# A change to a kernel

A Trainium2 kernel in raw Bass. Each change is traced through the code before it is run; then its result is given, and at the end why.

## The inputs

From the reference program:

~~~python
D_MODEL = 1024
BATCH = 1
SEQ = 512
DEPTH = 1
GRID_W = 64
CTX_LEN = 256
N_HEADS_NA = 8
HEAD_DIM_NA = 64
WIN_H = 8
WIN_W = 16
NA_QCOLS = 16
NA_KCOLS = 32
N_HEADS_MLA = 8
MLA_Q_RANK = 768
MLA_KV_RANK = 256
MLA_NOPE_DIM = 64
MLA_ROPE_DIM = 32
MLA_V_DIM = 64
D_FF = 2816
ROPE_BASE = 10000.0
RMS_EPS = 1e-6
ATTN_QBLOCK = 128
N_MOD = 9
HALF_STEP = 0.5
NA_WIDTH = N_HEADS_NA * HEAD_DIM_NA
MLA_QK_DIM = MLA_NOPE_DIM + MLA_ROPE_DIM
IN_SPLITS = (NA_WIDTH, 2 * NA_WIDTH, 3 * NA_WIDTH, 3 * NA_WIDTH + MLA_Q_RANK,
             3 * NA_WIDTH + MLA_Q_RANK + MLA_KV_RANK,
             3 * NA_WIDTH + MLA_Q_RANK + MLA_KV_RANK + MLA_ROPE_DIM)
IN_COLS = IN_SPLITS[-1] + 2 * D_MODEL
PLE_DIM = 256
ML_HEADS = 4
ML_DQK = 128
ML_DV = 256
ML_CONV = 4
ML_CHUNK = 64
SW_Q_HEADS = 16
SW_KV_HEADS = 4
SW_HEAD_DIM = 64
SW_WINDOW = 128
D_FF_2 = 4 * D_MODEL
EPS = 1e-6
ML_QK_W = ML_HEADS * ML_DQK
ML_V_W = ML_HEADS * ML_DV
SW_Q_W = SW_Q_HEADS * SW_HEAD_DIM
def setup_inputs(seed=0):
    out = dict(first_inputs(seed))
    for name, value in second_inputs(seed + 1).items():
        if name != "x":
            out[name + "_2"] = value
    return out
def setup_inputs(seed=0):
    import zlib
    import numpy as np
    out = dict(_drawn_inputs(seed))
    spreads = {}
    factors = {'norm_g': 4.601,
     'b_gate': 3.954,
     'g_q_lora': 8.0,
     'g_kv_lora': 8.0,
     'rpb': 8.0,
     'mlstm_norm_g_2': 4.099,
     'sinks_2': 36.306,
     'norm_ple_g_2': 35.088}
    for name, (base, spread) in spreads.items():
        noise = np.random.default_rng([zlib.crc32(name.encode()), seed]).standard_normal(out[name].shape)
        drawn = base * np.exp(spread * noise) if base else spread * noise
        out[name] = jnp.asarray(drawn.astype(out[name].dtype))
    for name, factor in factors.items():
        out[name] = (out[name] * factor).astype(out[name].dtype)
    return out
~~~

## The kernel

This version passes the check below. Parts that the changes do not touch are left out, as marked.

~~~python
from contextlib import ExitStack
import numpy as np
import concourse.bass as bass
from concourse import mybir
F32 = mybir.dt.float32
ALU = mybir.AluOpType
ACT = mybir.ActivationFunctionType
AX = mybir.AxisListType
P = 128
D = 1024
KC = D // P
S = 512
CTX = 256
T = S + CTX
# ... lines 15 to 17 left out
GRID_W, GRID_H = 64, 8
N_BLK, Q_COLS, K_COLS, WIN_W = 4, 16, 32, 16
K_START = [min(max(j * Q_COLS - WIN_W // 2, 0), GRID_W - K_COLS) for j in range(N_BLK)]
NA_HEADS, NA_D = 8, 64
ML_Q_RANK, ML_KV_RANK, NOPE, ROPE, V_D = 768, 256, 64, 32, 64
QK_D = NOPE + ROPE
QR, KVR = ML_Q_RANK // P, ML_KV_RANK // P
FF = 2816 // P
FF2 = 4 * D // P
RPB_H, RPB_W = 15, 31
BIAS_W = K_COLS + Q_COLS
X_HEADS, X_DK, X_DV = 4, 128, 256
SW_HEADS, SW_KV, SW_D, SW_W = 16, 4, 64, 128
RING = 4
UNIT = 16 * P
# ... lines 33 to 48 stand in the diff
        out[name] = at
        at += n
    return out, at
PARAM, N_PARAM = _places([("b_ada", 2 * N_MOD * KC), ("norm_g", 2 * 6 * KC), ("b_gate", 2 * KC), ("g_q", QR),
# ... lines 53 to 56 left out
LAT = [(0, S, 0)]
# ... lines 58 to 61 left out
def build(nc, xT, cB, w_ada, params, consts, weights, rpb, pT, out):
    with ExitStack() as ctx:
        def sb(name, n):
            return ctx.enter_context(nc.sbuf_tensor(name, [P, n], F32))
        def sem(name):
            return ctx.enter_context(nc.semaphore(name))
        def view(t, at, a, b):
            return t[:, at:at + a * b].rearrange("p (a b) -> p a b", a=a)
        bank = ctx.enter_context(nc.psum_tensor("banks", [P, 8, 512], F32))
        x_t = sb("residual", KC * T)
        h_t = sb("normed", KC * T)
        big = sb("big", 20736)
        ring = sb("weight_ring", RING * UNIT)
        sq_t = sb("scratch_a", 2 * T)
        tmp_t = sb("scratch_b", 2 * T)
# ... lines 77 to 79 left out
        bias_t = sb("rpb_rows", NA_HEADS * GRID_H * BIAS_W)
# ... lines 81 to 87 left out
        X = view(x_t, 0, KC, T)
        H = view(h_t, 0, KC, T)
# ... lines 90 to 102 left out
        def con(name, i, n, rows=P):
            return cst[0:rows, CONST[name] + i:CONST[name] + i + n]
        ident, ones = con("ident", 0, P), con("ones", 0, P)
        eps = par("eps")
        HID = view(big, 0, FF, T)
        QA = view(big, 0, 4, S)
        KA = view(big, 2048, 4, T)
        VA = view(big, 5120, 4, N_BLK * 256 + CTX)
        CQ = view(big, 10240, QR, S)
        CKV = view(big, 13312, KVR, T)
        KR = big[:, 14848:14848 + T]
        VN = view(big, 15616, 10, 512)
        KM = view(big, 2048, NA_HEADS, T)
        OM = view(big, 8192, 4, S)
        QM = view(big, 15616, NA_HEADS, S)
# ... lines 118 to 124 stand in the diff
        KS = view(big, 12288, SW_KV, S)
        VS = view(big, 14336, 4, 256)
        YA = view(big, 15360, 8, S)
        MR2 = view(big, 0, KC, S)
# ... lines 129 to 131 left out
        landed = [sem(f"weights_landed_{i}") for i in range(RING)]
        unit_begun = sem("unit_begun")
        inputs_landed, rpb_landed, stored = sem("inputs_landed"), sem("rpb_landed"), sem("output_stored")
        N_LOADS = 4
        dve_c = sem("dve_chain")
        def stages(count, name, *signals):
            shared = {s: sem(f"{name}_{s}") for s in signals}
            return [dict(shared, base=i * KC, turn=i) for i in range(count)]
        def st(name, *signals):
# ... lines 141 to 153 stand in the diff
        amla = st("att_mla", "s", "max", "exp", "norm", "t", "tc", "pv", "oc")
        asw = st("att_sw", "s", "biased", "max", "exp", "norm", "t", "tc", "pv", "oc")
        lora = st("lora", "sq", "sq_used", "root", "normed")
        gen = st("mla_gen", "kr", "kr_roped", "q", "qc", "rot", "q_roped", "k", "kc", "v", "vc")
        mrg1, mrg2 = stages(2, "merge", "done", "gate", "free")
        ple = st("ple", "done", "gate", "free")
        conv = st("conv", "raw", "mixed", "ready")
        prj2 = st("proj2", "done", "act", "dve")
# ... lines 162 to 167 stand in the diff
        def q_blocks(b):
            dst = QA[:, b, :].rearrange("p (j r c) -> p r j c", j=N_BLK, r=GRID_H)
            return dst, bank[:, 2 * (b % 3), :].rearrange("p (r j c) -> p r j c", r=GRID_H, j=N_BLK)
        def v_blocks(b):
            s = b % 3
            pairs = [(VA[:, b - 8, j * 256:(j + 1) * 256].rearrange("p (r w) -> p r w", w=K_COLS),
                      grid_cols(bank[:, 2 * s, :], K_START[j])) for j in range(N_BLK)]
            return pairs + [(VA[:, b - 8, N_BLK * 256:], bank[:, 2 * s + 1, 0:CTX])]
# ... lines 176 to 181 stand in the diff
        @block.sync
        def _(sp):
            def load(n, i, floats):
                if n + (0 if isinstance(i, int) else RING) >= RING:
                    sp.wait_ge(unit_begun, i * RING + (n - RING + 2))
                src = weights[n + RING * i] if isinstance(i, int) else \
                    weights[bass.ds(i * RING + n, 1)].rearrange("o p f -> p (o f)")
                sp.dma_start(slot(n, 0, floats), src[:, 0:floats]).then_inc(landed[n % RING], 16)
            sp.wait_ge(ada["landed2"], 16)
            for name, count, floats in UNITS:
                n, whole = BASE[name], 0
                if count // RING >= 2:
                    whole = count // RING
                    first = 1 if n < RING else 0
                    for j in range(RING * first):
                        load(n + j, 0, floats)
                    def body(i):
                        for j in range(RING):
                            load(n + j, i, floats)
                    rounds(sp, first, whole, body)
                for j in range(whole * RING, count):
                    load(n + j, 0, floats)
            for k in range(0, KC, 2):
                sp.wait_ge(nfin["ready"], 2 * KC + k + 2)
                sp.dma_start(out.rearrange("(k p) t -> p k t", p=P)[:, k:k + 2, :],
                             H[:, k:k + 2, 0:S]).then_inc(stored, 16)
            sp.wait_ge(stored, 16 * KC // 2)
        @block.tensor
        def _(pe):
            def begin(n, i=0):
                pe.wait_ge(landed[n % RING], i * 16 + 16 * (n // RING + 1))
            def mm(o, w, r, start, stop, first=False):
                ins = nc.tensor.matmul(o, w, r, start=start, stop=stop)
                if first:
                    ins.then_inc(unit_begun, 1)
                return ins
# ... lines 218 to 237 left out
            def out_chunks(g, free, n, i, o0, tiles, rhs, parts, per_unit, sums=None, peel=False):
                unit = -1
                for j in range(2):
                    if not (peel):
                        pe.wait_ge(free, o0 + (g["base"] + j - 1))
                    for t in range(tiles):
                        at = j * tiles + t
# ... lines 245 to 252 left out
                    if sums and not (peel and j == 0):
                        sg, banks = sums
                        pe.wait_ge(sg["sq"], o0 + (sg["base"] + j))
                        for (a, b, _), q in zip(parts, banks):
# ... lines 257 to 262 stand in the diff
                if units == RING:
                    rounds(pe, 1, KC // 2, lambda i: out_chunks(g, free, BASE[name], i, 2 * i, tiles, rhs, parts,
                                                                per_unit, sums))
                else:
                    for i in range(1, KC // 2):
                        out_chunks(g, free, BASE[name] + units * i, 0, 2 * i, tiles, rhs, parts, per_unit, sums)
                sg, banks = sums
                sum_squares(sg, KC - 1, parts, banks).then_inc(sg["sq_used"], 1)
# ... lines 271 to 313 left out
            def up_rounds(g, name, parts, ready):
                def body(i, first=False, count=RING, f0=0):
                    for j in range(count):
                        if not (first and j < 2):
                            pe.wait_ge(g["free"], RING * i + (f0 + j - 1))
                        swiglu_up(g, BASE[name] + f0 + j, i, j % 2, parts, ready, first and j == 0)
                body(0, first=True)
                rounds(pe, 1, FF // RING, body)
                body(0, count=FF % RING, f0=FF // RING * RING)
                pe.wait_ge(g["free"], FF)
# ... lines 324 to 448 left out
                      mla_values, 2, (4, 5), 2, 4)
            pe.wait_ge(amla["oc"], NA_HEADS)
            merged(mrg1, "merge1", 4, QA, OM)
# ... lines 452 to 459 stand in the diff
                if b % 2 == 0:
                    begin(n)
                if b >= 4:
                    pe.wait_ge(conv["mixed"], b - 3)
                for k in range(KC):
                    if b == 0:
                        pe.wait_ge(nmix["ready"], k + 1)
# ... lines 467 to 507 left out
            def sw_values(u):
                pair, blk = u // 4, u % 4
                at = 0
# ... lines 511 to 520 left out
            def og_chunk(b):
                at = 4 + b if b < 2 else 7
# ... lines 523 to 540 left out
            for h in range(X_HEADS):
# ... lines 542 to 567 left out
                for v in range(2):
                    pe.wait_ge(ml["sq"], 2 * h + v + 1)
                    last = nc.tensor.matmul(bank[:, 0, :], ones, SQ5[:, v, :], start=(v == 0), stop=(v == 1))
                last.then_inc(ml["ssq"], 1)
                for b in OG_IN[h][1:]:
                    og_chunk(b)
            pe.wait_ge(ml["root"], X_HEADS)
            pe.wait_ge(og["act"], 8)
# ... lines 576 to 598 stand in the diff
                s = o % 2
                begin(n)
                if o >= 2:
                    pe.wait_ge(ple["free"], o - 1)
                for k in range(KC):
                    if o == 0:
                        pe.wait_ge(nple["ready"], nple["base"] + k + 1)
# ... lines 606 to 614 left out
        def _(act):
# ... lines 616 to 621 left out
            def norm_squares(g, width, per_chunk):
                for k in range(KC):
                    if per_chunk:
                        act.wait_ge(g["xnew"], g["base"] + per_chunk * (k + 1))
                    if k >= 2:
                        act.wait_ge(g["sq_used"], g["base"] + k - 1)
                    A(SQ[:, k % 2, 0:width], X[:, k, 0:width], ACT.Square).then_inc(g["sq"], 1)
            def root(g, parts, banks, signal, features):
                for (a, b, _), n in zip(parts, banks):
                    A(rs[:, a:b], bank[:, n, 0:b - a], ACT.Sqrt, bias=eps, scale=1.0 / features).then_inc(signal, 1)
            def norm(g, parts, shift):
                act.wait_ge(g["sq_used"], g["base"] + KC)
                root(g, parts, (6, 5), g["root"], D)
                if shift is not None:
                    for k in range(KC):
                        for c, (a, b, col) in enumerate(parts):
                            act.wait_ge(g["scaled"], len(parts) * k + c + 1)
                            if shift == 0:
                                act.wait_ge(ada["got"], k + 2)
                            A(H[:, k, a:b], H[:, k, a:b], ACT.Identity,
                              bias=MODS[:, shift * KC + k, col:col + 1]).then_inc(g["ready"], 1)
            def post_norm(g, prev, parts):
                act.wait_ge(prev["sq_used"], prev["base"] + KC)
                root(g, parts, (4, 5), g["y_root"], D)
                norm_squares(g, parts[-1][1], len(parts))
            def swiglu(g, f, j, parts, peeled):
                act.wait_ge(g["done"], f + 1)
                if not peeled:
                    act.wait_ge(g["free"], f - 1)
                A(TMP[:, j, 0:S], bank[:, 3 * j, :], ACT.Silu).then_inc(g["act"], 1)
                if len(parts) == 2:
                    A(TMP[:, j, S:T], bank[:, 3 * j + 2, 0:CTX], ACT.Silu).then_inc(g["act"], 1)
            def down_out(g, o, j, parts, peeled):
# ... lines 655 to 660 left out
                for a, b, c in parts:
                    dst = H[:, o, a:b] if isinstance(o, int) else \
# ... lines 663 to 665 left out
            def down(g, parts):
                def body(i, peeled=False):
                    for j in range(2):
# ... lines 669 to 674 stand in the diff
                    act.wait_ge(g["done"], g["base"] + o + 1)
                    if o >= 2:
                        act.wait_ge(g["free"], g["base"] + o - 1)
                    for q, dst in ((0, SQ5), (1, TMP5)):
                        b = par("b_gate", q * KC + o) if bias else 0.0
                        A(dst[:, s, :], bank[:, 4 * s + q, :], ACT.Sigmoid, bias=b).then_inc(g["gate"], 1)
# ... lines 681 to 713 left out
            def proj_out(b):
# ... lines 715 to 722 left out
                dst = KR[0:m, :] if b == 20 else (KA if b < 8 else CKV)[:, b % 4 if b < 12 else b - 18, :]
# ... lines 724 to 762 left out
            def mla_exp(u):
                s = u % 2
                A(PM[:, u % 3, :], bank[:, 2 * s:2 * s + 2, :].rearrange("p a b -> p (a b)")[:, 0:T], ACT.Exp,
                  bias=stat_col(u, 0), accum_out=stat_col(u, 2)).then_inc(amla["exp"], 1)
            attention(amla, NA_HEADS * 4, mla_exp, lambda u: [384, 384],
                      lambda u, q, w: TMP[:, u % 2, q * w:(q + 1) * w], (4, 5))
            act.wait_ge(amla["pv"], NA_HEADS * 4)
            merge_gates(mrg1, True)
            act.wait_ge(mrg1["free"], KC)
# ... lines 772 to 785 stand in the diff
                A(QK[:, b, :], TMP5[:, b % 2, :], ACT.Silu).then_inc(conv["ready"], 1)
            for b in range(0, 20, 2):
                act.wait_ge(prj2["done"], b + 1)
                if b < 8:
                    A(VX[:, 0:2, (b // 2) * 256:(b // 2 + 1) * 256],
                      bank[:, b % 4, :].rearrange("p (t n) -> p t n", t=2), ACT.Copy).then_inc(prj2["act"], 1)
# ... lines 792 to 849 left out
                A(OG[b], OG[b], ACT.Sigmoid).then_inc(og["gate"], 1)
            act.wait_ge(ml["head"], X_HEADS)
            merge_gates(mrg2, False)
# ... lines 853 to 867 stand in the diff
                    if o >= 2:
                        act.wait_ge(nfin["xnew"], nfin["base"] + o - 1)
                    A(TMP5[:, o % 2, :], bank[:, 2 * (o % 2), :], ACT.Sigmoid).then_inc(ple["gate"], 1)
                if o >= 1:
                    k = o - 1
                    act.wait_ge(nfin["xnew"], nfin["base"] + k + 1)
# ... lines 874 to 878 left out
        def _(dve):
            V = nc.vector
            chain = [0]
            def link(ins):
                chain[0] += 1
                ins.then_inc(dve_c, 1)
                dve.wait_ge(dve_c, chain[0])
            def mark(ins):
                chain[0] += 1
                ins.then_inc(dve_c, 1)
                return chain[0]
            def norm(g, parts, scale, shifted):
                dve.wait_ge(g["root"], g["turn"] + len(parts))
                width = parts[-1][1]
                link(V.reciprocal(rs[:, 0:width], rs[:, 0:width]))
                for k in range(KC):
                    for a, b, col in parts:
                        V.scalar_tensor_tensor(H[:, k, a:b], X[:, k, a:b], scale(k, col), rs[:, a:b], ALU.mult,
                                               ALU.mult).then_inc(g["scaled"] if shifted else g["ready"], 1)
            def post_norm(g, parts, gate_row):
# ... lines 899 to 933 left out
            def ada_add(m, n, acc):
                if isinstance(m, int):
                    dst, bias = mods_t[:, m:m + n], par("b_ada", m, n)
                else:
                    dst, bias = mods_t[:, bass.ds(m, n)], prm[:, bass.ds(m + PARAM["b_ada"], n)]
# ... lines 939 to 946 left out
            def product(g, f, j, parts):
                def hid(a, b):
                    return HID[:, f, a:b] if isinstance(f, int) else \
                        HID[:, bass.ds(f, 1), a:b].rearrange("p o t -> p (o t)")
                n = len(parts)
                dve.wait_ge(g["act"], n * f + 1)
                if n == 2:
                    V.tensor_tensor(hid(0, S), TMP[:, j, 0:S], bank[:, 3 * j + 1, :], ALU.mult)
                    dve.wait_ge(g["act"], n * f + 2)
                    V.tensor_tensor(hid(S, T), TMP[:, j, S:T], bank[:, 3 * j + 2, CTX:2 * CTX],
# ... lines 957 to 962 stand in the diff
                V.tensor_tensor(x, x, bank[:, 2 * j, :], ALU.add).then_inc(g["xnew"], 1)
            def residual_adds(g, done):
                def body(i):
                    for j in range(2):
                        residual_add(g, done, 2 * i + j, j)
                rounds(dve, 0, KC // 2, body)
# ... lines 969 to 975 left out
                    V.tensor_tensor(dst[:, o, :], SQ5[:, s, :], TMP5[:, s, :], ALU.add).then_inc(g["free"], 1)
# ... lines 977 to 1026 left out
            for b in range(1, 21, 2):
                dve.wait_ge(proj["done"], b + 1)
                s = b % 3
                if b < 4:
                    dst, src = q_blocks(b)
# ... lines 1032 to 1038 left out
                else:
                    dst = (KA if b < 8 else CKV)[:, b % 4 if b < 12 else b - 18, :]
# ... lines 1041 to 1045 left out
            def na_maxima(u):
                dve.wait_ge(ana["bias"], u + 1)
                ins = V.tensor_tensor(bank[:, NA_S[u % 3], 0:256], bank[:, NA_S[u % 3], 0:256],
# ... lines 1049 to 1059 left out
            def na_take(h):
                e = NA_D * (h % 2)
                dst = QA[e:e + NA_D, h // 2, :].rearrange("p (r j c) -> p j r c", r=GRID_H, j=N_BLK)
# ... lines 1063 to 1095 left out
            def mla_maxima(u):
                s = u % 2
                V.tensor_reduce(stat_col(u, 0), bank[:, 2 * s:2 * s + 2, :].rearrange("p a b -> p (a b)")[:, 0:T],
                                AX.X, ALU.max, negate=True).then_inc(amla["max"], 1)
            def mla_take(h):
                e = V_D * (h % 2)
                return V.tensor_copy(OM[e:e + V_D, h // 2, :], bank[e:e + V_D, 6 + h % 2, :])
            attention(amla, NA_HEADS * 4, mla_maxima, plain_normalise(amla, PM, T), 4, mla_take)
            merge(mrg1, MR1)
# ... lines 1105 to 1115 stand in the diff
                dve.wait_ge(conv["raw"], b + 1)
                if b >= 2:
                    dve.wait_ge(conv["ready"], b - 1)
                acc = TMP5[:, b % 2, :]
                link(V.tensor_scalar(acc, bank[:, b % 4, :], par("conv", 4 * b + 3), None, ALU.mult))
                for back in range(1, 4):
                    ins = V.scalar_tensor_tensor(acc[:, back:S], bank[:, b % 4, 0:S - back],
# ... lines 1123 to 1148 left out
            def sw_maxima(u):
                s, pair, lo = u % 2, u // 4, (P if u % 4 == 0 else 0)
                rows = bank[:, 2 * s:2 * s + 2, lo:256]
# ... lines 1152 to 1179 left out
            V.tensor_tensor(ROWS[0:4, 4, :], ROWS[0:4, 3, :], ROWS[0:4, 5, :], ALU.add).then_inc(gate["rows"], 1)
            dve.wait_ge(gate["cols"], 1)
            V.tensor_copy(ACOL, bank[:, 7, 0:16].rearrange("p (c h) -> p c h", c=4)).then_inc(gate["ready"], 1)
            for h in range(X_HEADS):
# ... lines 1184 to 1209 left out
                for v in range(2):
                    ins = V.scalar_tensor_tensor(YA[:, 2 * h + v, :], YA[:, 2 * h + v, :], par("mlstm_g", 2 * h + v),
# ... lines 1212 to 1215 left out
            for b in range(8):
                dve.wait_ge(og["gate"], b + 1)
                if b == 0:
                    dve.wait_ge(ml["head"], X_HEADS)
                V.tensor_tensor(YA[:, b, :], YA[:, b, :], OG[b], ALU.mult).then_inc(og["free"], 1)
# ... lines 1221 to 1233 stand in the diff
                dve.wait_ge(ple["gate"], o + 1)
                V.tensor_tensor(TMP5[:, s, :], TMP5[:, s, :], bank[:, 2 * s + 1, :], ALU.mult).then_inc(ple["free"], 1)
                dve.wait_ge(ple["free"], o + 1)
                V.tensor_tensor(X[:, o, 0:S], X[:, o, 0:S], TMP5[:, s, :], ALU.add).then_inc(nfin["xnew"], 1)
            norm(nfin, LAT, plain("final_g"), False)
        @block.gpsimd
        def _(pool):
            for k in range(0, 2 * KC, 4):
                at = (k + KC) % (2 * KC)
# ... lines 1243 to 1257 left out
            for u in range(NA_HEADS * N_BLK):
                h, j = u // N_BLK, u % N_BLK
                if u >= 2:
                    pool.wait_ge(ana["biased"], u - 1)
                at = K_START[j] - Q_COLS * j + Q_COLS
# ... lines 1263 to 1270 stand in the diff
def _cols(v):
    return v.reshape(-1, P).T
def _weights(i):
    out = np.zeros((N_UNITS, P, UNIT), np.float32)
    def put(name, units):
        units = units.reshape(units.shape[0], P, -1)
        out[BASE[name]:BASE[name] + len(units), :, 0:units.shape[2]] = units
    def paired(w):
        t = _tiles(w).reshape(w.shape[1] // P, P, -1)
        return t.reshape(-1, 2, P, t.shape[2]).transpose(0, 2, 1, 3)
    put("up1", np.stack([_tiles(i["ffn1_w1"][0]), _tiles(i["ffn1_w3"][0])], 2).reshape(FF, P, -1))
    def down(w):
        return _tiles(w).reshape(KC, P, 2, -1).transpose(0, 2, 1, 3).reshape(2 * KC, P, -1)
# ... lines 1284 to 1291 left out
    put("ukv_v", _tiles(ukv[:, :, 1].reshape(ML_KV_RANK, 512), 512))
    gates = _tiles(w_in[:, 2592:])
    def with_branches(g, a, b):
        both = [np.concatenate([g[q * KC:(q + 1) * KC], _tiles(w)], 2) for q, w in ((0, a), (1, b))]
# ... lines 1296 to 1303 stand in the diff
    put("o_m", paired(w2[:, 2048:3072]))
    between = np.zeros((D, 28), np.float32)
    put("if_m", _tiles(np.concatenate([w2[:, 3072:3076], between, w2[:, 3076:3080]], 1), 36))
    put("q_sw", paired(w2[:, 3080:4104]))
    put("k_sw", paired(w2[:, 4104:4360]))
# ... lines 1309 to 1316 stand in the diff
    p = np.zeros((P, N_PARAM), np.float32)
    def put(name, a):
        p[0:a.shape[0], PARAM[name]:PARAM[name] + a.shape[1]] = a
# ... lines 1320 to 1335 left out
def _consts():
    c = np.zeros((P, N_CONST), np.float32)
    def put(name, a):
        c[0:a.shape[0], CONST[name]:CONST[name] + a.shape[1]] = a
# ... lines 1340 to 1346 left out
    for axis, pos in ((0, tok // GRID_W), (1, tok % GRID_W)):
        at = NOPE + axis * 2 * half
# ... lines 1349 to 1370 left out
def _rpb_rows(rpb):
    pad = np.pad(rpb, ((0, 0), (0, 0), (Q_COLS, Q_COLS + 1)))
    out = np.zeros((GRID_H, Q_COLS, NA_HEADS, GRID_H, BIAS_W), np.float32)
    for r in range(GRID_H):
        for c in range(Q_COLS):
            at = WIN_W - 1 - c
# ... lines 1377 to 1399 left out
~~~

## The check

Each version is built for the chip and then run in the instruction-level simulator with its race detector on. The run must end, and the outputs must be finite and agree with the reference within bounds. A version can fail by a data race, a semaphore race, a deadlock, NaN or inf, wrong values, a read of memory that it has not written, or a refusal by the build. The simulator fills memory that was never written with NaN and refuses most reads of bytes that still belong to an earlier tile.

## Change 1, to the kernel above

~~~diff
--- before.py
+++ after.py
@@ -33,16 +33,44 @@
 UNITS = [
     ("up1", FF, UNIT), ("down1", 16, 11 * P),
     ("proj", 10, UNIT), ("kr", 1, KC * QK_D), ("uq", 4, 2 * QR * QK_D), ("ukv_k", 1, NA_HEADS * KVR * NOPE),
-    ("ukv_v", 1, KVR * 512), ("merge1", 16, 12 * P), ("out1", 4, UNIT), ("up2", FF, UNIT), ("down2", 16, 11 * P),
+    ("ukv_v", 1, KVR * 512), ("merge1", 16, 12 * P), ("out1", 4, UNIT),
+    ("up2a", 16, UNIT), ("down2a", 4, UNIT), ("up2b", 6, UNIT), ("down2b", 4, UNIT), ("down2c", 4, 12 * P),
     ("qk_m", 4, UNIT), ("v_m", 4, UNIT), ("q_sw", 4, UNIT), ("k_sw", 1, UNIT), ("v_sw", 1, UNIT),
-    ("if_m", 1, KC * 36), ("o_m", 4, UNIT), ("merge2", 16, UNIT), ("out2", 4, UNIT), ("up3", 16, UNIT),
-    ("down3", 16, UNIT), ("ple", 8, 10 * P),
+    ("if_m", 1, KC * 36), ("o_m", 4, UNIT), ("merge2", 16, UNIT), ("out2", 4, UNIT),
+    ("up3a", 8, UNIT), ("down3a", 4, UNIT), ("up3b", 4, UNIT), ("down3b", 4, UNIT), ("up3c", 4, UNIT),
+    ("down3c", 8, UNIT), ("ple", 8, 10 * P),
 ]
 BASE, _n = {}, 0
 for _name, _count, _floats in UNITS:
     BASE[_name] = _n
     _n += _count
 N_UNITS = _n
+HALF = S // 2
+PHASE = 8
+UP2 = [BASE["up2a"] + f if f < 16 else BASE["up2b"] + f - 16 for f in range(FF)]
+UP3 = [BASE["up3a"] + j if j < 8 else BASE["up3b"] + j - 8 if j < 12 else BASE["up3c"] + j - 12 for j in range(16)]
+DOWN2 = [BASE["down2a"], BASE["down2b"], BASE["down2c"]]
+DOWN3 = [BASE["down3a"], BASE["down3b"], BASE["down3c"], BASE["down3c"] + 4]
+FFN2 = [("up", 0, 8), ("up", 8, 16), ("down", 0, 4), ("up", 16, 22), ("down", 1, 4), ("down", 2, 3)]
+FFN3 = [("up", 0, 4), ("up", 4, 8), ("down", 0, 4), ("up", 8, 12), ("down", 1, 4), ("up", 12, 16), ("down", 2, 4),
+        ("down", 3, 4)]
+V_FFN2, V_FFN3 = 0, FF + 12
+V_UP2 = [0, 8, 20]
+V_DOWN2 = [16, 26, 30]
+V_UP3 = [34, 38, 46, 54]
+V_DOWN3 = [42, 50, 58, 62]
+V_END = 66
+def unit_of(v):
+    for name, starts, units, per in (("UP2", V_UP2, UP2, 8), ("UP3", V_UP3, UP3, 4)):
+        for i, at in enumerate(starts):
+            if at <= v < at + per and per * i + v - at < len(units):
+                return units[per * i + v - at], 4
+    for starts, units in ((V_DOWN2, DOWN2), (V_DOWN3, DOWN3)):
+        for i, at in enumerate(starts):
+            if at <= v < at + 4:
+                return units[i] + v - at, 3 if (units is DOWN2 and i == 2) else 4
+def copied_upto(v):
+    return sum(1 for u in range(v + 1) if not any(at <= u < at + 4 for at in V_DOWN2[1:] + V_DOWN3))
 def _places(columns):
     at, out = 0, {}
     for name, n in columns:
@@ -118,7 +146,14 @@
         VM = view(big, 10240, 6, 512)
         PM = view(big, 13312, 3, T)
         MR1 = view(big, 2048, KC, S)
-        HID2 = view(big, 0, FF2, S)
+        HR = [view(big, 0, PHASE, S), view(big, 4096, PHASE, S)]
+        HT = view(big, 8192, 4, 4 * HALF)
+        TH = view(big, 12288, 4, 4 * HALF)
+        SUMS = [big[:, 16384:18432], big[:, 18432:20480]]
+        Y1, Y2 = H[:, :, S:S + HALF], X[:, :, S:S + HALF]
+        SQA, SQB = sq_t[:, 0:2 * S], tmp_t[:, 0:2 * S]
+        def tmps(s):
+            return [bias_t[:, (5 * s + i) * HALF:(5 * s + i + 1) * HALF] for i in range(5)]
         QK = view(big, 0, 8, S)
         VX = view(big, 4096, 4, 1024)
         QS = view(big, 8192, 8, S)
@@ -141,13 +176,14 @@
             return stages(1, name, *signals)[0]
         ada = st("ada", "c_landed", "silu", "landed0", "landed1", "landed2", "landed3", "pair_landed0", "pair_landed1", "done", "got")
         p_landed = sem("p_landed")
-        up1, up2, up3 = (st(f"up{i}", "done", "act", "free") for i in (1, 2, 3))
-        down1, out1, down2 = stages(3, "sublayer", "done", "free", "sq", "sq_used")
-        out2, down3 = stages(2, "add", "done")
+        up1 = st("up1", "done", "act", "free")
+        down1, out1 = stages(2, "sublayer", "done", "free", "sq", "sq_used")
+        out2 = st("add", "done")
         n0 = st("norm_0", "sq", "sq_used", "root", "scaled", "ready")
         na, nb = (st(f"norm_{n}", "y_root", "xnew", "sq", "sq_used", "root", "scaled", "ready") for n in ("a", "b"))
         nmix = st("norm_mix", "y_root", "xnew", "sq", "sq_used", "root", "ready")
-        nmlp, nple, nfin = stages(3, "norm_late", "xnew", "sq", "sq_used", "root", "ready")
+        nmlp, nfin = stages(2, "norm_late", "xnew", "sq", "sq_used", "root", "ready")
+        nple = st("norm_ple", "root", "ready")
         proj = st("proj", "done", "act", "dve")
         vt = st("vt", "done", "act", "dve")
         ana = st("att_na", "s", "bias", "biased", "max", "exp", "norm", "t", "tc", "pv", "oc")
@@ -162,6 +198,10 @@
         gate = st("gates", "pre", "exp", "lf", "soft", "rows", "cols", "ready")
         ml = st("mlstm", "bcast", "minus_m", "diag", "e", "s", "w", "used", "acc", "floor", "num", "sq", "ssq", "root", "head")
         og = st("ogate", "done", "act", "gate", "free")
+        sums, sums_c, prod = sem("weight_sums"), sem("weight_sums_chain"), sem("fast_products")
+        snap, c11, took = sem("first_copied"), sem("c11_taken"), sem("products_taken")
+        silued, hid, hts = sem("second_gate"), sem("hidden_done"), sem("row_sums")
+        sq2, sq3 = stages(2, "squares", "done", "added", "used")
         block = ctx.enter_context(nc.Block())
         def grid_cols(rows, first):
             return rows.rearrange("p (r w) -> p r w", w=GRID_W)[:, :, first:first + K_COLS]
@@ -176,6 +216,8 @@
         def slot(n, at=0, k=UNIT):
             base = (n % RING) * UNIT + at
             return ring[:, base:base + k]
+        def zones(v):
+            return [bank[:, 3 * (v % 2) + i, 0:HALF] for i in range(3)]
         def rounds(eng, lo, hi, body):
             with eng.Fori(lo, hi) as i:
                 body(i)
@@ -257,6 +299,63 @@
                             last = nc.tensor.matmul(bank[:, q, 0:b - a], ones, SQ[:, 1 - j, a:b],
                                                     start=(peel and j == 1), stop=False)
                         last.then_inc(sg["sq_used"], 1)
+            def fast(v, rows, t, rows_sem=None, rows_at=0, t_at=None):
+                n, kp = unit_of(v)
+                za, zb, zc = zones(v)
+                a = [slot(n, i * kp * P, kp * P) for i in range(4)]
+                w = [SUMS[v % 2][:, i * kp * P:(i + 1) * kp * P] for i in range(4)]
+                def product(z, stationary, moving, opens):
+                    for p in range(kp):
+                        last = nc.tensor.matmul(z, stationary[:, p * P:(p + 1) * P], moving[:, p, :],
+                                                start=opens and p == 0, stop=p == kp - 1, skip_group_check=True)
+                    return last.then_inc(prod, 1)
+                def raw(j, l):
+                    return rows[:, j * kp:(j + 1) * kp, l * HALF:(l + 1) * HALF]
+                def total(i):
+                    return t[:, i, 0:kp * HALF].rearrange("p (k t) -> p k t", k=kp)
+                begin(n)
+                if v >= 2:
+                    pe.wait_ge(c11, copied_upto(v - 2))
+                    pe.wait_ge(took, 5 * (v - 1))
+                for p in range(kp):
+                    if rows_sem is not None:
+                        pe.wait_ge(rows_sem, rows_at + p)
+                    last = mm(za, a[0][:, p * P:(p + 1) * P], raw(0, 0)[:, p, :], p == 0, p == kp - 1, p == 0)
+                last.then_inc(prod, 1)
+                pe.wait_ge(sums, v + 1)
+                if t_at is not None:
+                    pe.wait_ge(hts, t_at + 2)
+                product(zb, w[1], total(1), True)
+                product(zc, w[0], total(0), True)
+                if t_at is not None:
+                    pe.wait_ge(hts, t_at + 3)
+                pe.wait_ge(took, 5 * v + 1)
+                product(zb, w[2], total(2), False)
+                pe.wait_ge(snap, v + 1)
+                product(za, a[1], raw(1, 0), False)
+                if t_at is not None:
+                    pe.wait_ge(hts, t_at + 4)
+                pe.wait_ge(took, 5 * v + 2)
+                product(zb, a[3], total(3), False)
+                pe.wait_ge(took, 5 * v + 3)
+                product(zc, w[3], raw(1, 1), False)
+            def fast_up(vs, normed=None, t_at=None):
+                for v in vs:
+                    if normed is not None and v == vs[0]:
+                        fast(v, H, TH, normed["ready"], normed["base"] + 1, t_at)
+                    else:
+                        fast(v, H, TH)
+            def fast_down(v0, i, t, hidden, t_at):
+                pe.wait_ge(hid, hidden)
+                for v in range(v0, v0 + 4):
+                    fast(v, HR[i % 2], t, t_at=t_at if v == v0 else None)
+            def squares_total(g):
+                pe.wait_ge(g["added"], 2 * g["turn"] + 2)
+                nc.tensor.matmul(bank[:, 6, :], ones, SQA[:, 0:S], start=True, stop=False)
+                nc.tensor.matmul(bank[:, 6, :], ones, SQA[:, S:2 * S], start=False, stop=False)
+                pe.wait_ge(g["done"], 4 * g["turn"] + 4)
+                nc.tensor.matmul(bank[:, 6, :], ones, SQB[:, 0:S], start=False, stop=False)
+                nc.tensor.matmul(bank[:, 6, :], ones, SQB[:, S:2 * S], start=False, stop=True).then_inc(g["used"], 1)
             def out_projection(g, free, name, tiles, rhs, parts, per_unit, sums):
                 units = 2 * tiles // per_unit
                 out_chunks(g, free, BASE[name], 0, 0, tiles, rhs, parts, per_unit, sums, peel=True)
@@ -452,8 +551,13 @@
             pe.wait_ge(mrg1["free"], KC)
             out_projection(out1, out1["free"], "out1", KC, MR1, LAT, 16, (out1, (4, 5)))
             norm_sums(nb, LAT)
-            up_rounds(up2, "up2", LAT, nb["ready"])
-            out_projection(down2, down2["free"], "down2", FF, HID, LAT, 11, (down2, (4, 5)))
+            fast_up(range(0, 8), nb, 0)
+            fast_up(range(8, 16))
+            fast_down(16, 0, HT, 8, 4)
+            fast_up(range(20, 26))
+            fast_down(26, 1, HT, 16, 8)
+            fast_down(30, 2, TH, 22, 12)
+            squares_total(sq2)
             norm_sums(nmix, LAT)
             for b in range(8):
                 n = BASE["qk_m"] + b // 2
@@ -576,23 +680,15 @@
             merged(mrg2, "merge2", 8, YA, QS, og["free"])
             pe.wait_ge(mrg2["free"], 2 * KC)
             out_projection(out2, nmlp["xnew"], "out2", KC, MR2, LAT, 16, (nmlp, (6,)))
-            def up3_round(i, first=False):
-                for j in range(8):
-                    n = BASE["up3"] + j // 2
-                    if j % 2 == 0:
-                        begin(n, i)
-                    if not (first and j < 4):
-                        pe.wait_ge(up3["free"], 8 * i + (j - 3))
-                    for k in range(KC):
-                        if first and j == 0:
-                            pe.wait_ge(nmlp["ready"], nmlp["base"] + k + 1)
-                        last = mm(bank[:, j % 4, :], slot(n, ((j % 2) * KC + k) * P, P), H[:, k, 0:S], k == 0,
-                                  k == KC - 1, j % 2 == 0 and k == 0)
-                    last.then_inc(up3["done"], 1)
-            up3_round(0, True)
-            rounds(pe, 1, FF2 // 8, up3_round)
-            pe.wait_ge(up3["free"], FF2)
-            out_projection(down3, nple["xnew"], "down3", FF2, HID2, LAT, 16, (nple, (6,)))
+            fast_up(range(34, 38), nmlp, 16)
+            fast_up(range(38, 42))
+            fast_down(42, 0, HT, 26, 20)
+            fast_up(range(46, 50))
+            fast_down(50, 1, HT, 30, 24)
+            fast_up(range(54, 58))
+            fast_down(58, 2, HT, 34, 28)
+            fast_down(62, 3, TH, 38, 32)
+            squares_total(sq3)
             pe.wait_ge(p_landed, 16)
             for o in range(KC):
                 n = BASE["ple"] + o
@@ -669,6 +765,39 @@
                         down_out(g, 2 * i + j, j, parts, peeled)
                 body(0, True)
                 rounds(act, 1, KC // 2, body)
+            def fast_snap(v):
+                s1 = tmps(v % 2)[0]
+                act.wait_ge(prod, 7 * v + 1)
+                if v >= 2:
+                    act.wait_ge(took, 5 * (v - 1))
+                A(s1, zones(v)[0], ACT.Copy).then_inc(snap, 1)
+            def up2_units(vs):
+                for v in vs:
+                    u2, g1 = tmps(v % 2)[1], tmps(v % 2)[4]
+                    fast_snap(v)
+                    act.wait_ge(prod, 7 * v + 5)
+                    A(g1, zones(v)[0], ACT.Silu).then_inc(c11, 1)
+                    act.wait_ge(took, 5 * (v + 1))
+                    A(u2, u2, ACT.Silu).then_inc(silued, 1)
+            def up3_units(v0, i):
+                if i >= 2:
+                    act.wait_ge(prod, 7 * (V_DOWN3[i - 2] + 4))
+                for j in range(4):
+                    fast_snap(v0 + j)
+                    act.wait_ge(prod, 7 * (v0 + j) + 5)
+                    A(HR[i % 2][:, 2 * j, 0:HALF], zones(v0 + j)[0], ACT.Copy).then_inc(c11, 1)
+            def last_down(v0, rows, g):
+                for m in range(4):
+                    fast_snap(v0 + m)
+                    if m >= 1:
+                        squares(v0, m - 1, rows, g)
+                squares(v0, 3, rows, g)
+            def squares(v0, m, rows, g):
+                act.wait_ge(took, 5 * (v0 + m + 1))
+                if m >= 2:
+                    act.wait_ge(g["added"], 2 * g["turn"] + m - 1)
+                A((SQA if m == 0 else SQB).rearrange("p (k t) -> p k t", k=2), rows[:, 2 * m:2 * m + 2, 0:S],
+                  ACT.Square).then_inc(g["done"], 1)
             def merge_gates(g, bias):
                 for o in range(KC):
                     s = o % 2
@@ -772,14 +901,18 @@
             down(out1, LAT)
             post_norm(nb, out1, LAT)
             norm(nb, LAT, 6)
-            def up2_act(i, peeled=False):
-                for j in range(2):
-                    swiglu(up2, 2 * i + j, j, LAT, peeled)
-            up2_act(0, True)
-            rounds(act, 1, FF // 2, up2_act)
-            act.wait_ge(up2["free"], FF)
-            down(down2, LAT)
-            post_norm(nmix, down2, LAT)
+            up2_units(range(0, 16))
+            for v in range(16, 20):
+                fast_snap(v)
+                act.wait_ge(prod, 7 * v + 5)
+                A(Y1[:, 2 * (v - 16), :], zones(v)[0], ACT.Copy).then_inc(c11, 1)
+            up2_units(range(20, 26))
+            for v in range(26, 30):
+                fast_snap(v)
+            last_down(30, H, sq2)
+            act.wait_ge(sq2["used"], 1)
+            root(nmix, LAT, (6,), nmix["y_root"], D)
+            norm_squares(nmix, S, 1)
             norm(nmix, LAT, None)
             for b in range(8):
                 act.wait_ge(conv["mixed"], b + 1)
@@ -853,15 +986,19 @@
             act.wait_ge(mrg2["free"], 2 * KC)
             norm_squares(nmlp, S, 1)
             norm(nmlp, LAT, None)
-            def up3_act(i, peeled=False):
-                for j in range(8):
-                    act.wait_ge(up3["done"], 8 * i + j + 1)
-                    dst = HID2[:, 8 * i + j, :] if isinstance(i, int) else \
-                        HID2[:, bass.ds(8 * i + j, 1), :].rearrange("p o t -> p (o t)")
-                    A(dst, bank[:, j % 4, :], ACT.Relu).then_inc(up3["act"], 1)
-            rounds(act, 0, FF2 // 8, up3_act)
-            norm_squares(nple, S, 1)
-            norm(nple, LAT, None)
+            up3_units(34, 0)
+            up3_units(38, 1)
+            for v in range(42, 46):
+                fast_snap(v)
+            up3_units(46, 2)
+            for v in range(50, 54):
+                fast_snap(v)
+            up3_units(54, 3)
+            for v in range(58, 62):
+                fast_snap(v)
+            last_down(62, X, sq3)
+            act.wait_ge(sq3["used"], 2)
+            root(nple, LAT, (6,), nple["root"], D)
             for o in range(KC + 1):
                 if o < KC:
                     act.wait_ge(ple["done"], o + 1)
@@ -957,6 +1094,77 @@
                                     ALU.mult).then_inc(g["free"], 1)
                 else:
                     V.tensor_tensor(hid(0, S), TMP[:, j, 0:S], bank[:, 3 * j + 1, :], ALU.mult).then_inc(g["free"], 1)
+            def row_sums(dst, rows, kp):
+                def raw(j, l):
+                    return rows[:, j * kp:(j + 1) * kp, l * HALF:(l + 1) * HALF]
+                def total(i):
+                    return dst[:, i, 0:kp * HALF].rearrange("p (k t) -> p k t", k=kp)
+                at = row_sums_done[0]
+                V.tensor_tensor(total(0), raw(0, 1), raw(0, 0), ALU.subtract).then_inc(hts, 1)
+                dve.wait_ge(hts, at + 1)
+                V.tensor_tensor(total(1), raw(1, 1), total(0), ALU.subtract).then_inc(hts, 1)
+                V.tensor_tensor(total(2), raw(1, 1), raw(0, 1), ALU.subtract).then_inc(hts, 1)
+                dve.wait_ge(hts, at + 2)
+                V.tensor_tensor(total(3), raw(1, 0), total(1), ALU.subtract).then_inc(hts, 1)
+                row_sums_done[0] += 4
+            row_sums_done = [0]
+            def fast_heads(v, last22):
+                s1, u2, u3, _, _ = tmps(v % 2)
+                _, zb, zc = zones(v)
+                dve.wait_ge(dve_c, chain[0])
+                dve.wait_ge(prod, 7 * v + 2)
+                dve.wait_ge(snap, v + 1)
+                V.tensor_tensor(u2, zb, s1, ALU.add).then_inc(took, 1)
+                dve.wait_ge(prod, 7 * v + 4)
+                V.tensor_tensor(u3, zb, s1, ALU.add).then_inc(took, 1)
+                dve.wait_ge(took, 5 * v + 2)
+                V.tensor_tensor(last22, zc, u3, ALU.add).then_inc(took, 1)
+                dve.wait_ge(took, 5 * v + 3)
+            def fast_c21(v, dst):
+                dve.wait_ge(prod, 7 * v + 6)
+                V.tensor_tensor(dst, zones(v)[1], tmps(v % 2)[0], ALU.add).then_inc(took, 1)
+            def fast_c12(v, dst):
+                dve.wait_ge(prod, 7 * v + 7)
+                return V.tensor_tensor(dst, zones(v)[2], tmps(v % 2)[1], ALU.add).then_inc(took, 1)
+            def up2_unit(v, f):
+                _, u2, u3, x22, g1 = tmps(v % 2)
+                dst = HR[f // PHASE % 2][:, f % PHASE, :]
+                if f >= 2:
+                    dve.wait_ge(hid, f - 1)
+                fast_heads(v, x22)
+                fast_c21(v, u3)
+                dve.wait_ge(took, 5 * v + 4)
+                dve.wait_ge(c11, copied_upto(v))
+                mark(V.tensor_tensor(dst[:, 0:HALF], u3, g1, ALU.mult))
+                fast_c12(v, u2)
+                dve.wait_ge(silued, f + 1)
+                V.tensor_tensor(dst[:, HALF:S], x22, u2, ALU.mult).then_inc(hid, 1)
+            def up3_unit(v, hr, t):
+                fast_heads(v, hr[:, t + 1, HALF:S])
+                fast_c21(v, hr[:, t + 1, 0:HALF])
+                fast_c12(v, hr[:, t, HALF:S])
+                dve.wait_ge(took, 5 * v + 5)
+                dve.wait_ge(c11, copied_upto(v))
+                rows = hr[:, t:t + 2, :]
+                V.scalar_tensor_tensor(rows, rows, 0.0, rows, ALU.max, ALU.mult).then_inc(hid, 1)
+            def down2_first(v, o):
+                fast_heads(v, Y2[:, o + 1, :])
+                fast_c21(v, Y1[:, o + 1, :])
+                fast_c12(v, Y2[:, o, :])
+            def down_add(v, o, old1, old2, new1, new2):
+                _, u2, u3, x22, _ = tmps(v % 2)
+                fast_heads(v, x22)
+                link(V.tensor_tensor(u2, u2, old2[:, o, :], ALU.add))
+                mark(V.tensor_tensor(new2[:, o + 1, :], x22, old2[:, o + 1, :], ALU.add))
+                dve.wait_ge(prod, 7 * v + 5)
+                mark(V.tensor_tensor(new1[:, o, :], zones(v)[0], old1[:, o, :], ALU.add))
+                fast_c21(v, u3)
+                dve.wait_ge(took, 5 * v + 4)
+                mark(V.tensor_tensor(new1[:, o + 1, :], u3, old1[:, o + 1, :], ALU.add))
+                fast_c12(v, new2[:, o, :])
+            def add_squares(g, m):
+                dve.wait_ge(g["done"], 4 * g["turn"] + m + 1)
+                V.tensor_tensor(SQA, SQA, SQB, ALU.add).then_inc(g["added"], 1)
             def residual_add(g, done, o, j):
                 dve.wait_ge(done, o + (g["base"] + 1))
                 x = X[:, o, 0:S] if isinstance(o, int) else X[:, bass.ds(o, 1), 0:S].rearrange("p o t -> p (o t)")
@@ -1105,11 +1313,30 @@
             dve.wait_ge(out1["free"], 2 * KC)
             post_norm(nb, LAT, GATE2)
             norm(nb, LAT, modulated(SCALE3), True)
-            def up2_dve(i):
-                for j in range(2):
-                    product(up2, 2 * i + j, j, LAT)
-            rounds(dve, 0, FF // 2, up2_dve)
-            dve.wait_ge(down2["free"], 3 * KC)
+            dve.wait_ge(nb["ready"], KC)
+            row_sums(TH, H, 4)
+            for f in range(8):
+                up2_unit(f, f)
+            dve.wait_ge(hid, 8)
+            row_sums(HT, HR[0], 4)
+            for f in range(8, 16):
+                up2_unit(f, f)
+            for m in range(4):
+                down2_first(16 + m, 2 * m)
+            dve.wait_ge(prod, 7 * 20)
+            dve.wait_ge(hid, 16)
+            row_sums(HT, HR[1], 4)
+            for f in range(16, 22):
+                up2_unit(f + 4, f)
+            dve.wait_ge(prod, 7 * 26)
+            dve.wait_ge(hid, 22)
+            row_sums(TH, HR[0], 3)
+            for m in range(4):
+                down_add(26 + m, 2 * m, Y1, Y2, Y1, Y2)
+            for m in range(4):
+                down_add(30 + m, 2 * m, Y1, Y2, H[:, :, 0:HALF], H[:, :, HALF:S])
+                if m >= 2:
+                    add_squares(sq2, m - 1)
             post_norm(nmix, LAT, GATE3)
             norm(nmix, LAT, plain("mix_g"), False)
             for b in range(8):
@@ -1221,13 +1448,36 @@
             merge(mrg2, MR2)
             residual_adds(nmlp, out2["done"])
             norm(nmlp, LAT, plain("mlp_g"), False)
-            def up3_dve(i):
-                for j in range(8):
-                    dve.wait_ge(up3["act"], 8 * i + j + 1)
-                    h = HID2[:, bass.ds(8 * i + j, 1), :].rearrange("p o t -> p (o t)")
-                    V.scalar_tensor_tensor(h, bank[:, j % 4, :], 0.0, h, ALU.max, ALU.mult).then_inc(up3["free"], 1)
-            rounds(dve, 0, FF2 // 8, up3_dve)
-            residual_adds(nple, down3["done"])
+            XA, XB = X[:, :, 0:HALF], X[:, :, HALF:S]
+            dve.wait_ge(nmlp["ready"], KC)
+            row_sums(TH, H, 4)
+            for j in range(4):
+                up3_unit(34 + j, HR[0], 2 * j)
+            dve.wait_ge(hid, 26)
+            row_sums(HT, HR[0], 4)
+            for j in range(4):
+                up3_unit(38 + j, HR[1], 2 * j)
+            for m in range(4):
+                down_add(42 + m, 2 * m, XA, XB, XA, XB)
+            dve.wait_ge(hid, 30)
+            row_sums(HT, HR[1], 4)
+            for j in range(4):
+                up3_unit(46 + j, HR[0], 2 * j)
+            for m in range(4):
+                down_add(50 + m, 2 * m, XA, XB, XA, XB)
+            dve.wait_ge(hid, 34)
+            row_sums(HT, HR[0], 4)
+            for j in range(4):
+                up3_unit(54 + j, HR[1], 2 * j)
+            dve.wait_ge(prod, 7 * 58)
+            dve.wait_ge(hid, 38)
+            row_sums(TH, HR[1], 4)
+            for m in range(4):
+                down_add(58 + m, 2 * m, XA, XB, XA, XB)
+            for m in range(4):
+                down_add(62 + m, 2 * m, XA, XB, XA, XB)
+                if m >= 2:
+                    add_squares(sq3, m - 1)
             norm(nple, LAT, plain("ple_g"), False)
             for o in range(KC):
                 s = o % 2
@@ -1263,8 +1513,28 @@
                 nc.gpsimd.tensor_tensor(bm_t[:, 256 * (u % 2):256 * (u % 2) + 256].rearrange("p (a k) -> p a k", a=8),
                                         BIAS[:, h, :, at:at + K_COLS], con("na_mask", j * K_COLS, K_COLS).unsqueeze(1)
                                         .to_broadcast([P, GRID_H, K_COLS]), ALU.add).then_inc(ana["bias"], 1)
+            def weight_sums(v):
+                n, kp = unit_of(v)
+                a11, a12, a21, a22 = (slot(n, i * kp * P, kp * P) for i in range(4))
+                w = [SUMS[v % 2][:, i * kp * P:(i + 1) * kp * P] for i in range(4)]
+                T = nc.gpsimd.tensor_tensor
+                pool.wait_ge(landed[n % RING], 16 * (n // RING + 1))
+                if v >= 2:
+                    pool.wait_ge(prod, 7 * (v - 1))
+                T(w[2], a11, a21, ALU.subtract).then_inc(sums_c, 1)
+                T(w[0], a21, a22, ALU.add)
+                pool.wait_ge(sums_c, 2 * v + 1)
+                T(w[1], a22, w[2], ALU.subtract).then_inc(sums_c, 1)
+                pool.wait_ge(sums_c, 2 * v + 2)
+                T(w[3], a12, w[1], ALU.subtract).then_inc(sums, 1)
+            pool.wait_ge(amla["oc"], NA_HEADS)
+            for v in range(V_FFN3):
+                weight_sums(v)
             pool.wait_ge(og["free"], 8)
             pool.dma_start(PE2, pT).then_inc(p_landed, 16)
+            pool.wait_ge(mrg2["free"], 2 * KC)
+            for v in range(V_FFN3, V_END):
+                weight_sums(v)
 def _tiles(w, cols=P):
     k, n = w.shape
     return w.reshape(k // P, P, n // cols, cols).transpose(2, 1, 0, 3)
@@ -1296,8 +1566,14 @@
         return np.stack(both, 1).reshape(2 * KC, P, -1)
     put("merge1", with_branches(gates, i["w_o_na"][0], i["w_o_mla"][0]))
     put("out1", paired(i["w_out"][0]))
-    put("up2", np.stack([_tiles(i["ffn2_w1"][0]), _tiles(i["ffn2_w3"][0])], 2).reshape(FF, P, -1))
-    put("down2", down(i["ffn2_w2"][0]))
+    up2 = np.stack([_tiles(i["ffn2_w1"][0]), _tiles(i["ffn2_w3"][0])], 2).reshape(FF, P, -1)
+    put("up2a", up2[0:16])
+    put("up2b", up2[16:22])
+    def down_part(w, a, b):
+        return paired(w[a * P:b * P])
+    put("down2a", down_part(i["ffn2_w2"][0], 0, 8))
+    put("down2b", down_part(i["ffn2_w2"][0], 8, 16))
+    put("down2c", down_part(i["ffn2_w2"][0], 16, 22))
     w2 = i["w_in_2"][0]
     put("qk_m", paired(w2[:, 0:1024]))
     put("v_m", _tiles(w2[:, 1024:2048], 256))
@@ -1309,8 +1585,13 @@
     put("v_sw", _tiles(w2[:, 4360:4616], 256))
     put("merge2", with_branches(_tiles(w2[:, 4616:]), i["w_branch_a_2"][0], i["w_branch_b_2"][0]))
     put("out2", paired(i["w_out_2"][0]))
-    put("up3", paired(i["w_up_2"][0]))
-    put("down3", down(i["w_down_2"][0]))
+    up3 = paired(i["w_up_2"][0])
+    put("up3a", up3[0:8])
+    put("up3b", up3[8:12])
+    put("up3c", up3[12:16])
+    put("down3a", down_part(i["w_down_2"][0], 0, 8))
+    put("down3b", down_part(i["w_down_2"][0], 8, 16))
+    put("down3c", np.concatenate([down_part(i["w_down_2"][0], a, a + 8) for a in (16, 24)]))
     put("ple", np.concatenate([_tiles(i["w_ple_gate_2"][0]), _tiles(i["w_ple_proj_2"][0])], 2).reshape(KC, P, -1))
     return out
 def _params(i):
~~~

### Trace

1. Hunks in order.
 - UNITS: splits up2, down2, up3 and down3 into parts; adds the V_* tables, `unit_of` and `copied_upto`.
 - Views: HID2 goes. HR, HT, TH and SUMS (in `big`), Y1/Y2 (tails of H and X), SQA/SQB and `tmps` (in `bias_t`) arrive.
 - Semaphores: up2, up3, down2 and down3 go. `stages(3, "norm_late", ...)` becomes `stages(2, ...)` for nmlp and nfin, and nple becomes its own `st("norm_ple", ...)`. The sums, prod, snap, c11, took, hid, hts and squares semaphores are added.
 - `zones`: banks 0 to 2 or 3 to 5, 256 columns.
 - Tensor: `fast`, `squares_total`, and new FFN2 and FFN3 sequences.
 - Scalar: snaps, copies, squares, roots from bank 6.
 - Vector: row sums, heads, adds.
 - Pool: `weight_sums`, two runs.
 - Host packing: matching splits.
 The sync block has no hunk.

2. Unit order. v 0-15 is up2a, 16-19 down2a, 20-25 up2b, 26-29 down2b, 30-33 down2c. From 34: up3a to 41, down3a to 45, up3b to 49, down3b to 53, up3c to 57, down3c to 65. This is the UNITS order, so one `unit_begun` per `fast` (p == 0) matches the loads. For up2b, count 6 gives `count // RING` = 1, and the unrolled loop loads it. down2c has 12*P floats, which is 4 blocks of kp = 3.

3. Could a ring slot be reloaded while Pool still reads it? Loading n waits for unit n-3 to have begun. `fast` for n-4 sits before it on the tensor queue and has waited `pe.wait_ge(sums, v + 1)`, which Pool's last subtraction for that unit raises. That wait protects the slot.

4. Algebra. With A split by output tile and by K half, w0 = A21+A22, w1 = A22-A11+A21, w2 = A11-A21, w3 = A12-w1. The totals are T1 = B12-B11, T2 = B22-T1, T3 = B22-B12, and B21-T2.
 zb gives P6, then P6+P7, then the last product with its sign already turned. zc gives P5, then P5+P3. za gives P1, then P1+P2.
 u2 = P1+P6, u3 = u2+P7, C22 = P5+u3, C21 = zb+s1, C12 = zc+u2. All four agree with the product. `paired` puts two output tiles side by side with K contiguous, and the up2 stack does so with w1 and w3, so the four `slot` parts are A11, A12, A21, A22.

5. PSUM order. prod counts 7v+1 (za), +2 (zb), +3 (zc), +4 (zb), +5 (za), +6 (zb), +7 (zc). Is any zone rewritten while it is read?
 za's second write waits `snap`, zb's second waits took 5v+1, its third waits 5v+2, and zc's second waits 5v+3. At v = 2 the first write to banks 0-2 waits c11 = `copied_upto(0)` = 1 and took 5. The three zones are separate banks, so a bank collision between two zones does not arise. `down_add` reads za on the vector queue before the signals for 5v+4 and 5v+5, and that queue is FIFO.

6. Row sums. hts grows by 4 per call: t_at = 0 (TH), 4, 8, 12 in FFN2, then 16, 20, 24, 28, 32. Nine calls match. TH is rewritten after `7 * 26`, when units 20-25 have read it; HT after `7 * 20`. In FFN3 TH waits `7 * 58`, and HT's rewrites follow `down_add`, which waited for prod 7v+7 of the last reader. HR[0] at v = 46 waits prod 7*46 on Scalar, and HR[1] at v = 54 waits 7*54.

7. Squares. done reaches 4 per turn and added reaches 2. Square m = 2 waits added 1, which Vector gives after `down_add` of the third unit; that needs its snap, issued earlier. Square m = 3 waits added 2, which needs done 3 and `down_add` of the fourth unit, whose snap is also issued earlier. No cycle lies here. `squares_total` takes SQA with the sums and SQB with the fourth.

8. Spaces. SUMS occupies 16384 to 20480 of 20736 floats. In the second run Pool waits `mrg2["free"], 2 * KC`, after which YA (15360 to 19456) has been read by merge2. `tmps` ends at 2560 of 3072 in `bias_t`. Where PE2 and OG lie is left out, so nothing is concluded about them.

9. Now the renumbered norm stages. In `stages`, base = i * KC over shared semaphores. Before the change nmlp, nple and nfin had bases 0, 8 and 16 on one `norm_late_ready`. After it nmlp has base 0 and nfin has base 8, while nple signals `norm_ple_ready`.
 Users that say `nfin["base"]` or `g["base"]` follow: the tensor wait `nple["base"] + k + 1` becomes k + 1, and Scalar's `nfin["xnew"]` wait uses its base. `dve.wait_ge(g["root"], g["turn"] + len(parts))` wants 1 for nmlp, 2 for nfin and 1 for nple on its own semaphore. These hold.

10. Does any wait still carry the old base as a literal? The sync block has `sp.wait_ge(nfin["ready"], 2 * KC + k + 2)`, and no hunk covers it. For k = 0 it wants 18, and for k = 6 it wants 24.

11. Who increments that semaphore? Vector's `norm` with shifted False does `.then_inc(g["scaled"] if shifted else g["ready"], 1)` once per chunk and part. For nmlp with LAT that is 8. For nfin it is 8, ending at 16. `norm(nple, ...)` adds its 8 to the separate semaphore. Scalar's `norm` increments ready only when `shift is not None`, and nmlp passes None. The printed final sequence has one `norm(nfin, LAT, plain("final_g"), False)`. The total is therefore 16, which never reaches 18.

12. Could the wait pass another way? Nothing printed clears or adds to it. The first output DMA is never issued, `stored` stays at 0, and `sp.wait_ge(stored, 16 * KC // 2)` cannot pass either. The other engines run to their ends while the sync queue stands still.

13. Weighing. The arithmetic, zones, ring and buffer reuse close on printed lines. The stuck wait is certain on every schedule, since its bound exceeds all the increments. It is met at the end of the run, so a race in unseen placements (PE2 or OG under SUMS or `tmps`) could come first, and no printed line shows one. The forecast is a hang of the sync engine at its first output store.

Verdict before the run: it deadlocks (chance of passing: 3 in 100).

### Result

The version deadlocked.

~~~text
DeadlockException: Deadlock detected!
simulate(): machine quiescent with 5 timeline(s) still parked — deadlock:
  The program has branches, so an instruction said to be still to come may never run.
  Core 0: SP is stuck at I-605 (DMACopy, kernel.py:248): norm_late_ready (Sem157) is 16 and must be >= 18. Everything found on this core that adds to it has run; DVE I-12238 (TensorScalarPtr, kernel.py:1033) is the last in program order.
  Core 0: PL is stuck at I-12904 (EventSemaphore, just after kernel.py:1529): barrier_Pool_Activation_PE_DVE_SP_gather (Sem96) is 3 and must be >= 4. SP I-12901 (Drain, just after kernel.py:248) would add 1, but comes 5 instructions after I-605, where SP is stuck.
  Core 0: PE is stuck at I-12898 (EventSemaphore, just after kernel.py:263): barrier_Pool_Activation_PE_DVE_SP_release (Sem97) is 0 and must be >= 1. PL I-12905 (EventSemaphore) would add 4, but comes 1 instruction after I-12904, where PL is stuck.
  Core 0: ACT is stuck at I-12896 (EventSemaphore, just after kernel.py:727): barrier_Pool_Activation_PE_DVE_SP_release (Sem97) is 0 and must be >= 1. PL I-12905 (EventSemaphore) would add 4, but comes 1 instruction after I-12904, where PL is stuck.
  Core 0: DVE is stuck at I-12900 (EventSemaphore, just after kernel.py:1033): barrier_Pool_Activation_PE_DVE_SP_release (Sem97) is 0 and must be >= 1. PL I-12905 (EventSemaphore) would add 4, but comes 1 instruction after I-12904, where PL is stuck.
~~~

## Trying a fix

Steps 9 to 11 found this fault: SP's I-605 is the first output store, whose literal `2 * KC + k + 2` wants 18 while `norm_late_ready` ends at 16, since `nple` left that group. The wait must take `nfin["base"]`; the other four timelines are parked behind SP.

~~~diff
--- before.py
+++ after.py
@@ -245,5 +245,5 @@
                     load(n + j, 0, floats)
             for k in range(0, KC, 2):
-                sp.wait_ge(nfin["ready"], 2 * KC + k + 2)
+                sp.wait_ge(nfin["ready"], nfin["base"] + k + 2)
                 sp.dma_start(out.rearrange("(k p) t -> p k t", p=P)[:, k:k + 2, :],
                              H[:, k:k + 2, 0:S]).then_inc(stored, 16)
~~~

With base 8 the four waits want 10, 12, 14 and 16, which the final norm reaches after writing the matching chunks of `H`; the eight increments of `nmlp` cannot pass them early. The other engines had already reached the closing barrier, so no second hang is expected. The stores now run for the first time, so wrong values from the seven-product layers or a race of these reads could still show. Chance of passing: 90 in 100.

The patched version passed the check.

The run confirms that the store waits 10, 12, 14 and 16 can be met, and that the stores, which the failing version never issued, bring no race or wrong value in the simulator; the patched version was not run on a chip. The patch cures the fault: each store again waits for its own two chunks of `H`. No overlap or part of the change is given up.

## Why change 1 failed

The deciding rule is the code's arithmetic: a wait for at least a count can pass only if the increments reach that count. Before the change, three norms of eight brought the shared semaphore to 24, exactly what the k = 6 store asked for. A chip would hang too (not run): no increment exists that could release SP, and the Trainium skill's page on debugging hangs names unsatisfiable semaphore waits as a usual cause.

The trace in hindsight. Steps 10 and 11 decided it, and they hold. Recounted: `unit_begun` must reach n-2 before load n, so unit n-3 has begun; nine `row_sums` calls match t_at 0 to 32; YA ends at 19456 and SUMS at 20480; `tmps` ends at 2560 of 3072.

Step 8 left PE2 and OG open because their lines are left out. The patched version differs from the failing one in one line only, so it has the same placements, and the simulator reported no race there; that settles nothing about a chip. The same pass supports the closings of steps 3 to 7 within the simulator. The trace named no second fault.

To carry over. When a change removes or moves a stage that shares a counting semaphore, recompute the final count and compare it with every wait on it, above all waits on other engines that write the base as a literal such as `2 * KC`.
